# A change to a kernel

A Trainium2 kernel in raw Bass. Each change is traced through the code before it is run; then its result is given, and at the end why.

## The inputs

From the reference program:

~~~python
D_MODEL = 1024
BATCH = 1
SEQ = 512
DEPTH = 1
DILATED_GROUPS = ((128, 1), (512, 4), (2048, 16))
N_ATT_GROUPS = 3
ATT_HEADS_PER_GROUP = 4
ATT_HEAD_DIM = 128
ATT_WIDTH = N_ATT_GROUPS * ATT_HEADS_PER_GROUP * ATT_HEAD_DIM
ATT_OUT_WIDTH = ATT_HEADS_PER_GROUP * ATT_HEAD_DIM
ATT_Q_BLOCK = 128
ROPE_THETA = 500000.0
ROPE_DIMS = ATT_HEAD_DIM // 4
MLSTM_HEADS = 4
MLSTM_WIDTH = D_MODEL
MLSTM_HEAD_DIM = MLSTM_WIDTH // MLSTM_HEADS
MLSTM_CHUNK = 64
CONV_WIDTH = 4
D_FF = ((8 * D_MODEL // 3 + 127) // 128) * 128
RMS_EPS = 1e-6
COL_SIZES = (ATT_WIDTH, ATT_WIDTH, ATT_WIDTH, 2 * MLSTM_WIDTH, MLSTM_WIDTH, MLSTM_WIDTH,
             MLSTM_HEADS, MLSTM_HEADS, D_MODEL, D_MODEL)
IN_WIDTH = 3 * ATT_WIDTH + 4 * MLSTM_WIDTH + 2 * MLSTM_HEADS + 2 * D_MODEL
DEPTH_2 = 2
N_MIXERS = 2
N_HEADS = 16
HEAD_DIM = 64
N_KV_HEADS = 4
GROUP = N_HEADS // N_KV_HEADS
IDX_HEADS = 8
IDX_DIM = 64
TOPK_MAX = 256
Q_BLOCK = 128
ROPE_THETA_2 = 10000.0
CONV_WIDTH_2 = 3
def setup_inputs(seed=0):
    out = dict(first_inputs(seed))
    for name, value in second_inputs(seed + 1).items():
        if name != "x":
            out[name + "_2"] = value
    return out
def setup_inputs(seed=0):
    import zlib
    import numpy as np
    out = dict(_drawn_inputs(seed))
    spreads = {}
    factors = {'conv_b': 8.0,
     'mlstm_i_bias': 64.0,
     'ffn2_post_g': 3.201,
     'norm1_g_2': 6.359,
     'norm2_g_2': 8.0,
     'attn_q_norm_g_2': 8.0,
     'attn_k_norm_g_2': 8.0,
     'idx_k_ln_g_2': 8.0,
     'idx_k_ln_b_2': 8.0}
    for name, (base, spread) in spreads.items():
        noise = np.random.default_rng([zlib.crc32(name.encode()), seed]).standard_normal(out[name].shape)
        drawn = base * np.exp(spread * noise) if base else spread * noise
        out[name] = __import__('jax').numpy.asarray(drawn.astype(out[name].dtype))
    for name, factor in factors.items():
        out[name] = (out[name] * factor).astype(out[name].dtype)
    return out
~~~

## The kernel

This version passes the check below. Parts that the changes do not touch are left out, as marked.

~~~python
from contextlib import ExitStack
import numpy as np
import concourse.bass as bass
from concourse import mybir
F32 = mybir.dt.float32
F32R = mybir.dt.float32r
BF16 = mybir.dt.bfloat16
I32 = mybir.dt.int32
ALU = mybir.AluOpType
ACT = mybir.ActivationFunctionType
AX = mybir.AxisListType
P = 128
T = 512
D = 1024
DK = D // P
FF = 2816
FK = FF // P
EPS = 1e-6
NEG = -3.0e38
MASKED = -1.0e30
# ... lines 21 to 32 left out
STAGES = [
# ... lines 34 to 48 left out
def constants():
# ... lines 50 to 55 left out
    near, last = np.where(d >= 0, 0.0, MASKED), np.where(d <= 0, 0.0, MASKED)
# ... lines 57 to 75 left out
    turn = np.where(np.arange(32) < 16, -1.0, 1.0)[:, None]
# ... lines 77 to 80 left out
class Tally:
# ... lines 82 to 85 left out
    def tick(self, sem, *event, n=1):
        self.count[sem] += n
        if event:
            self.mark(sem, *event)
        return self.sems[sem], n
    def mark(self, sem, *event):
        assert event not in self.value, event
        self.value[event] = (sem, self.count[sem])
    def at(self, *event):
        return ("pe", 1) if self.known is None else self.known[event]
    def here(self, sem):
        return sem, self.count[sem]
class Waits:
    def __init__(self, engine, sems):
        self.engine, self.sems, self.made = engine, sems, {}
    def wait_ge(self, sem, value):
        if self.made.get(sem, 0) < value:
            self.made[sem] = value
            self.engine.wait_ge(self.sems[sem], value)
# ... lines 105 to 136 left out
PAIRED = FK // 2
# ... lines 138 to 142 left out
SUMS = {2: 0, 1: 1, 6: 2, 7: 3}
PLAIN = {5: (0, 1), 3: (1, 1), 4: (1, 0)}
# ... lines 145 to 154 stand in the diff
def weight_chunks(A):
    out, ring, users = [], [0], {}
# ... lines 157 to 177 left out
    def swiglu(wg, wu, wd):
        for n in range(FK):
            cols(wg, n * P)
            cols(wu, n * P)
        if wd is not None:
            second(wd, FK, "F")
    def by_products(f):
        first = len(out)
        for mul, i in LOADED:
            nk = len(steps_of(i))
            if (mul, i) in KEPT:
                put([(0, factor(A, f, mul, i))], nk, 512, ("S", i - 2), first + LOADED.index(KEPT[mul, i]))
            else:
                put([(0, factor(A, f, mul, i))], nk, 512)
# ... lines 192 to 207 left out
        cols(A["w_att_branch"][0], n * P, P, 0, 4)
    for n in range(DK):
# ... lines 210 to 216 stand in the diff
        cols(w, c0)
    for c in range(8):
        cols(w, c * P)
    second(A["attn_w_out_2"][0], DK, "D")
    swiglu(A["ffn_w_gate_2"][0], A["ffn_w_up_2"][0], None)
    by_products(2)
    w = A["conv_w_in_2"][0]
    for n in range(DK):
        for j in (1, 2, 0):
            cols(w, j * D + n * P)
    second(A["conv_w_out_2"][0], DK, "K")
    swiglu(A["ffn_w_gate_2"][1], A["ffn_w_up_2"][1], None)
# ... lines 229 to 235 stand in the diff
ANGLES, SINES = F2 + 30, F2 + 42
NORMED = {1: 4.0, 2: 1.0, 3: 4.0}
GATED = {4: (0, 0), 5: (0, 1), 6: (1, 0), 7: (1, 1)}
SHIFTED = {3: (0, 0), 4: (0, 1), 5: (1, 0), 6: (1, 1)}
def raw_part(m, j):
    _, nk, n, _, _ = m["plan"][j]
    return m["RAWD"][:, j % NRAW, 0:nk, :] if n == 512 else m["RAW"][:, j % NRAW, 0:nk, 0:n]
def weight_part(m, part, j):
    _, nk, n, slot, _ = m["plan"][j]
    if n != 512:
        return m[part][:, slot, 0:nk, 0:n]
    if slot in range(NSPL):
        return m[part + "r"][:, slot, 0:nk, :]
    if slot[0] == "S":
        return m["KEPT"][:, slot[1], ("WH", "WL").index(part), 0:nk, :]
    return m[part + slot[0]][:, slot[1], 0:nk, :]
S2, A21, A11, S3, S1, A12 = 1, 2, 4, 5, 6, 7
BANK = {2: 0, 4: 0, 1: 2, 7: 2, 6: 4, 5: 6, 3: 6}
def left(m, mul):
    U8, HX = m["U8R"], m["HX"]
    return {2: (U8[:, 3], U8[:, A21]), 6: (U8[:, 0], U8[:, S2]), 5: (HX[:, 0], U8[:, A11]), 1: (HX[:, 1], U8[:, S3]),
            4: (U8[:, 2], U8[:, S1]), 3: (U8[:, 3], U8[:, A12]), 7: (U8[:, 4], U8[:, 5])}[mul]
def left_ready(f, mul, j):
# ... lines 259 to 267 stand in the diff
def two_halves(ap):
    return ap.rearrange("p (b t) -> p b t", b=2)
def modulation(layer, c):
    row = {1: 0, 2: 1, 4: 2, 5: 3}.get(c // 2)
# ... lines 272 to 275 left out
def shift_column(m, r, k):
    layer, j = SHIFTED[r]
    c = 48 * layer + 24 * j + k
    return m["MOD"][:, c:c + 1]
SMALL = dict(near=(0, 8), far=(8, 16), spread=(16, 48), moved=(48, 56), least=(56, 60), part=(60, 68), sum=(68, 72),
# ... lines 281 to 302 left out
def prob_part(m, p, e):
    W = (PAIRS[p][0] + 1) * P
# ... lines 305 to 313 left out
def tensor_program(pe, t, m):
    w, at, tick, behind = Waits(pe, t.sems), t.at, t.tick, Behind()
    PS, C, TS, SETS = m["PS"], m["C"], m["TS"], m["SETS"]
# ... lines 317 to 327 left out
        for _ in range(4):
# ... lines 329 to 345 left out
        hi, lo, name = x
# ... lines 347 to 367 left out
    def turn(r, tb):
        for h in range(2):
            b = tb + 4 * h
            w.wait_ge(*at("y", r, tb, h))
            clear(b)
            for j in range(3):
                pe.transpose(PS[:, b, j * P:(j + 1) * P], m["Y"][:, tb % 2, h, j * P:(j + 1) * P], ident)
            pe.transpose(PS[:, b, 3 * P:4 * P], m["Y"][:, tb % 2, h, 3 * P:4 * P], ident).then_inc(*tick("pe", "tr", r, tb, h))
            free[b] = ("H", r, tb, h)
    def head(r, banks):
        i0 = at_i["chunk"]
        at_i["chunk"] += len(banks)
        def part(c, t0, nt):
# ... lines 381 to 407 left out
    def down(r, x, nk):
        hi, lo, name = x
# ... lines 410 to 412 left out
        def piece(e, tb, half):
            i, ts = i0 + half * n + e, slice(tb * P, (tb + 1) * P)
# ... lines 415 to 439 left out
        for tb in range(4):
# ... lines 441 to 453 left out
        for tb in range(2):
            for h in range(2):
                free[tb + 4 * h] = ("H", r, tb, h)
    def down_by_products(r, f):
# ... lines 458 to 460 left out
        def piece(mul, i, rows):
# ... lines 462 to 465 left out
            for row in rows:
# ... lines 467 to 469 left out
                elif i == 0:
                    w.wait_ge(*at({4: "second", 3: "sum", 7: "begun"}[mul], r, row))
                for e, j in enumerate(steps_of(i)):
                    ts = slice(row * P, row * P + P)
# ... lines 474 to 476 left out
                    pe.matmul(PS[:, b, :], lo[:, j, ts], wh[:, e, :], start=False, stop=False, skip_group_check=True)
                    ins = pe.matmul(PS[:, b, :], hi[:, j, ts], wl[:, e, :], start=False, stop=j == PAIRED - 1,
                                    skip_group_check=True)
            if rows[-1] == 1:
                ins.then_inc(*tick("pe", "mm", c))
                if i == 5:
                    t.mark("pe", "product", r, mul, 1)
            elif i == 5:
                ins.then_inc(*tick("pe", "product", r, mul, rows[-1]))
# ... lines 486 to 488 left out
        for i in (0, 1):
# ... lines 490 to 499 stand in the diff
            for h in range(2):
# ... lines 501 to 507 left out
    def ffn(f, r, between=None):
        head(r, [0, 1, 2])
        for n in range(FK):
            for u in range(2):
                if at_i["chunk"] <= (F1, F2, F3, F4)[f] + 2 * n + u:
# ... lines 513 to 519 stand in the diff
    h = (HH, HL, None)
    w.wait_ge(*at("c"))
    turn_vectors(0)
    turn(0, 0)
    turn(0, 1)
# ... lines 525 to 535 left out
        for _ in range(18):
# ... lines 537 to 550 left out
        for _ in range(4):
# ... lines 552 to 557 left out
        for tb in range(3):
# ... lines 559 to 581 left out
        for tb in range(4):
# ... lines 583 to 602 left out
        for tb in range(4):
# ... lines 604 to 615 left out
        for tb in range(4):
# ... lines 617 to 624 left out
        for n, turn in enumerate(TURNS):
# ... lines 626 to 648 left out
        for _ in range(5):
# ... lines 650 to 684 left out
        for tb in range(4):
# ... lines 686 to 701 left out
        for _ in range(2):
# ... lines 703 to 706 left out
        for tb in range(3):
# ... lines 708 to 788 left out
        for tb in range(3):
# ... lines 790 to 796 left out
        for _ in range(2):
# ... lines 798 to 804 left out
        for _ in range(3):
# ... lines 806 to 808 left out
    def indexer():
        while not {("qi", 0), ("qi", 1), ("qi", 2), ("qi", 3), "wi", "ki2"} <= known:
            yield
        for tb in BLOCKS[1:]:
            W, ts = (tb + 1) * P, slice(tb * P, (tb + 1) * P)
            for hh in range(9):
                if hh < 8:
# ... lines 816 to 819 left out
                    pe.matmul(PS[:, b, 0:W], QI[r, hh // 2, ts], KI[r, 0:W], start=True, stop=True).then_inc(
# ... lines 821 to 830 left out
        for tb in range(4):
# ... lines 832 to 847 left out
        for _ in range(5):
# ... lines 849 to 855 left out
        for tb in range(3):
# ... lines 857 to 863 left out
    def scores(p):
        tb, c = pairs[p]
        W = (tb + 1) * P
# ... lines 867 to 878 left out
        tb, c = pairs[p]
# ... lines 880 to 888 left out
        tb, c = pairs[p]
# ... lines 890 to 973 left out
def scalar_program(a, t, m):
    w, at, tick, here, behind = Waits(a, t.sems), t.at, t.tick, t.here, Behind()
    PS, C, TS, SETS, NB, Y = m["PS"], m["C"], m["TS"], m["SETS"], m["NB"], m["Y"]
# ... lines 977 to 979 left out
    def act(out, of, func, *event, **k):
        return a.activation(out, of, func, **k).then_inc(*tick("act", *event))
# ... lines 982 to 985 left out
        for _ in range(4):
# ... lines 987 to 1012 left out
        for _ in range(plan[i][1] // 2):
# ... lines 1014 to 1022 left out
    def col(c):
        return NB[:, c:c + 1]
    def square_x(r, tb):
        w.wait_ge(*at("x", r, tb))
        if tb > 1:
            w.wait_ge(*at("tr", r, tb - 2, 1))
# ... lines 1029 to 1039 stand in the diff
    def high_turned(r, tb):
        ts = slice(tb * P, (tb + 1) * P)
        for h in range(2):
            w.wait_ge(*at("tr", r, tb, h))
            ps = PS[:, tb + 4 * h, :].rearrange("p (k t) -> p k t", t=P)
            if r and r not in SHIFTED:
                act(HH[:, 4 * h:4 * h + 4, ts], ps, ACT.Copy, "H", r, tb, h, "hi")
                continue
            for j in range(4):
                k, event = 4 * h + j, ("H", r, tb, h, "hi") if j == 3 else ()
                if r:
                    act(HH[:, k, ts], ps[:, j, :], ACT.Identity, *event, bias=shift_column(m, r, k))
                else:
                    act(HH[:, k, ts], ps[:, j, :], ACT.Copy, *event, scale=vec(m, "ffn1_pre_g", k))
    def down(r, nk):
# ... lines 1055 to 1062 left out
        a.activation(col(24), eps, ACT.Sqrt).then_inc(*tick("act"))
# ... lines 1064 to 1075 left out
        for tb in range(2):
# ... lines 1077 to 1086 left out
        square_x(r, 3)
        high_turned(r, 2)
        high_turned(r, 3)
    def ffn(f, r):
        head()
        base = (F1, F2, F3, F4)[f]
        for n in range(FK):
# ... lines 1094 to 1096 left out
            s = TS[:, n % 2, :]
            w.wait_ge(*at("mm", base + 2 * n))
# ... lines 1099 to 1111 stand in the diff
    def down_by_products(r, f):
        i0 = at_i["chunk"]
        at_i["chunk"] += len(LOADED)
        behind.finish()
        U8, U8R = m["U8"], m["U8R"]
        def upto(mul, i):
            highs(i0 + LOADED.index((mul, i)))
        def near(i):
            w.wait_ge(*at("mm", i0 - 1))
            act(m["HX"][:, :, pair(i), :], U8[:, A11:S3 + 1, pair(i), :], ACT.Copy, "near", f, "hi", i)
        def later(i):
            w.wait_ge(*at("mm", i0 + LOADED.index((2, i))))
            act(U8R[:, 2:4, pair(i), :], U8[:, S1:A12 + 1, pair(i), :], ACT.Copy, "later", f, "hi", i)
# ... lines 1125 to 1132 stand in the diff
                act(m["ADA"][:, row, :], PS[:, row, :], ACT.Copy, "second", r, row)
        upto(2, 1)
# ... lines 1135 to 1156 left out
        last(0)
        later(5)
        upto(5, 2)
        last(1)
        upto(5, 3)
        last(2)
        upto(5, 4)
        second()
        last(3)
        upto(1, 4)
        last(4)
        upto(4, 0)
# ... lines 1169 to 1187 stand in the diff
    a.activation(col(24), eps, ACT.Sqrt).then_inc(*tick("act"))
    square_x(0, 0)
    square_x(0, 1)
# ... lines 1191 to 1195 left out
    square_x(0, 2)
    highs(2)
    high_turned(0, 2)
    square_x(0, 3)
# ... lines 1200 to 1202 left out
    def gates():
# ... lines 1204 to 1208 left out
        w.wait_ge(*here("act"))
        act(nz, nz, ACT.Exp, scale=-1.0)
        w.wait_ge(*here("act"))
        act(nz, nz, ACT.Ln, "nz", bias=C[0:4, C_ONE:C_ONE + 1])
        for _ in range(10):
# ... lines 1214 to 1216 left out
        for _ in range(6):
# ... lines 1218 to 1231 left out
        for _ in range(3):
# ... lines 1233 to 1264 left out
    def attention(hd, s, tok):
# ... lines 1266 to 1271 left out
        for tb in range(4):
# ... lines 1273 to 1284 left out
        part = small(m, "part")
        w.wait_ge(*at("part in", hd))
# ... lines 1287 to 1291 left out
        for n, turn in enumerate(TURNS):
# ... lines 1293 to 1307 left out
        for _ in range(5):
# ... lines 1309 to 1354 left out
        for _ in range(2):
# ... lines 1356 to 1385 left out
    first = [SETS[:, 0, 8, :], m["FG"][:, 0:T], m["FG"][:, T:2 * T]]
# ... lines 1387 to 1451 left out
        for _ in range(2):
# ... lines 1453 to 1457 left out
        for _ in range(3):
# ... lines 1459 to 1461 left out
    def indexer():
        while not {("qi", 0), ("qi", 1), ("qi", 2), ("qi", 3), "wi", "ki2"} <= known:
            yield
        rel, last = 0, None
        for tb in BLOCKS[1:]:
            W = (tb + 1) * P
            for hh in range(9):
                if hh < 8:
                    b = take_s()
                    w.wait_ge(*at("is", tb, hh))
                    if rel > 1:
                        w.wait_ge(*at("idx", tb if hh > 1 else last, (hh - 2) % 8))
# ... lines 1474 to 1477 left out
            last = tb
# ... lines 1479 to 1497 left out
        for _ in range(5):
            yield
        yield from rope(j, ("k", c))
        for _ in range(4):
# ... lines 1502 to 1524 left out
        tb, c = pairs[p]
# ... lines 1526 to 1529 left out
    def turned(p):
        W = (pairs[p][0] + 1) * P
# ... lines 1532 to 1617 left out
def vector_program(v, t, m):
    w, at, tick, here, behind = Waits(v, t.sems), t.at, t.tick, t.here, Behind()
    PS, C, TS, SETS, NB, Y, GP, GN = (m[n] for n in ("PS", "C", "TS", "SETS", "NB", "Y", "GP", "GN"))
# ... lines 1621 to 1623 left out
    def tt(out, x, y, op, *event):
        return v.tensor_tensor(out, x, y, op).then_inc(*tick("dve", *event))
    def ts(out, x, s1, s2, op0, op1, *event):
        return v.tensor_scalar(out, x, s1, s2, op0, op1).then_inc(*tick("dve", *event))
    def ts1(out, x, s1, op0, *event):
        return v.tensor_scalar(out, x, s1, None, op0).then_inc(*tick("dve", *event))
    def stt(out, x, s, y, op0, op1, *event):
        return v.scalar_tensor_tensor(out, x, s, y, op0, op1).then_inc(*tick("dve", *event))
    def copy(out, x, *event):
        return v.tensor_copy(out, x).then_inc(*tick("dve", *event))
    def recip(out, x, *event):
        return v.reciprocal(out, x).then_inc(*tick("dve", *event))
    def done():
        w.wait_ge(*here("dve"))
# ... lines 1638 to 1641 left out
        for _ in range(4):
# ... lines 1643 to 1667 left out
        for _ in range(plan[i][1] // 2):
# ... lines 1669 to 1682 left out
    def col(c):
        return NB[:, c:c + 1]
    def half_x(tb, h):
        return X[:, tb, h * 512:(h + 1) * 512]
    def tiles(r):
        T0, T1, GA = m["T0"], m["T1t"], m["GB" if r == 5 else "GA"]
        if r in GATED and r != 5:
            w.wait_ge(*at("gp", r))
# ... lines 1691 to 1699 left out
    def first_half(r):
        tiles(r)
        w.wait_ge(*at("gp", r))
        if r in NORMED:
            w.wait_ge(*at("fs", r, 0, 3))
            ts(NB[:, 4:8], NB[:, 0:4], NORMED[r] / D, NORMED[r] * EPS, ALU.mult, ALU.add, "fs bias", r)
        done()
        for tb in range(4):
# ... lines 1708 to 1713 left out
    def add(r, tb):
        if r in NORMED:
            w.wait_ge(*at("fs", r, 1, tb))
            tt(PS[:, 4 + tb, :], PS[:, 4 + tb, :], GP[:, 1, :], ALU.mult)
            w.wait_ge(*at("fstd", r, tb))
# ... lines 1719 to 1772 left out
        for tb in range(2):
# ... lines 1774 to 1783 left out
    def angles():
# ... lines 1785 to 1812 left out
        ts(m["COS"], pf, SIN_MAX, -SIN_MAX, ALU.min, ALU.max)
# ... lines 1814 to 1816 left out
        ts(m["SIN"], ang, SIN_MAX, -SIN_MAX, ALU.min, ALU.max, "angles")
    def ffn(f, r, between=None):
        head()
        base = (F1, F2, F3, F4)[f]
        for n in range(FK):
            for u in range(2):
                if at_i["chunk"] <= base + 2 * n + u:
                    fm()
# ... lines 1825 to 1831 stand in the diff
                if n % 2:
                    done()
                    tt(U8[:, S2, j, :], U8[:, S1, j, :], U8[:, A12, j, :], ALU.subtract)
                    tt(U8[:, S1, j, :], U8[:, S1, j, :], U8[:, A21, j, :], ALU.subtract)
                    done()
                    tt(U8[:, S3, j, :], U8[:, A12, j, :], U8[:, S1, j, :], ALU.subtract, "sums", f, j)
                    low_part(U8R[:, S2:A21 + 1, j, :], U8[:, S2:A21 + 1, j, :], U8R[:, 0:4:3, j, :], ("U", f, "hi", j), "U", f, j)
                continue
            if n > 1:
                w.wait_ge(*at("U", f, "hi", n - 2))
            tt(p, s, PS[:, bu, :], ALU.mult, "p", f, n)
            t.mark("dve", "ev", base + 2 * n + 1)
# ... lines 1844 to 1850 stand in the diff
    U8, U8R, E = m["U8"], m["U8R"], m["ADA"]
    def down_by_products(r, f):
        i0 = at_i["chunk"]
        at_i["chunk"] += len(LOADED)
# ... lines 1855 to 1861 stand in the diff
        def later(i):
            low_part(U8R[:, S1:A12 + 1, pair(i), :], U8[:, S1:A12 + 1, pair(i), :], U8R[:, 2:4, pair(i), :],
                     ("later", f, "hi", i), "later", f, i)
        def scaled(b, h):
# ... lines 1866 to 1871 stand in the diff
                w.wait_ge(*at("second", r, row))
                tt(E[:, row, :], E[:, row, :], PS[:, 6 + row, :], ALU.add, "sum", r, row)
        def taken_from_first():
            w.wait_ge(*at("product", r, 1, 1))
            done()
            for row in range(2):
                tt(E[:, row, :], PS[:, 2 + row, :], E[:, row, :], ALU.subtract, "difference", r, row)
        def onto_sixth():
            w.wait_ge(*at("gp", r))
            w.wait_ge(*at("product", r, 6, 1))
            done()
            for row in range(2):
                tt(PS[:, 4 + row, :], PS[:, 4 + row, :], E[:, row, :], ALU.add, "with six", r, row)
        def last(i):
# ... lines 1886 to 1894 stand in the diff
        upto(2, 2)
# ... lines 1896 to 1900 left out
        if r == 5:
            w.wait_ge(*at("gp", r))
# ... lines 1903 to 1919 left out
        last(0)
        upto(5, 2)
        later(5)
        upto(1, 2)
# ... lines 1924 to 1929 stand in the diff
        last(3)
# ... lines 1931 to 1933 left out
        last(4)
        upto(4, 1)
        taken_from_first()
# ... lines 1937 to 1975 stand in the diff
        if r == 7:
# ... lines 1977 to 2020 left out
        for _ in range(4):
# ... lines 2022 to 2026 left out
        for _ in range(4):
# ... lines 2028 to 2037 left out
        for _ in range(9):
# ... lines 2039 to 2048 left out
        for _ in range(3):
# ... lines 2050 to 2075 left out
    def attention(hd, s, tok):
# ... lines 2077 to 2079 left out
        moved, part, lowest = small(m, "moved"), small(m, "part"), small(m, "least")
# ... lines 2081 to 2117 left out
        w.wait_ge(*at("part", hd))
# ... lines 2119 to 2142 left out
        for tb in range(4):
# ... lines 2144 to 2162 left out
        for _ in range(5):
# ... lines 2164 to 2210 left out
        for _ in range(2):
# ... lines 2212 to 2224 left out
        for tb in range(3):
# ... lines 2226 to 2254 left out
    first = [SETS[:, 0, 8, :], m["FG"][:, 0:T], m["FG"][:, T:2 * T]]
    for n in range(DK):
        i, _ = side_fm()
# ... lines 2258 to 2264 left out
        i, _ = side_fm()
# ... lines 2266 to 2328 left out
        for _ in range(2):
# ... lines 2330 to 2338 left out
        for _ in range(3):
# ... lines 2340 to 2353 left out
        for tb in BLOCKS[1:]:
# ... lines 2355 to 2371 left out
    def choose():
        for tb in BLOCKS[1:]:
# ... lines 2374 to 2386 left out
            v.tensor_scalar(gt, sc, thr, None, ALU.is_gt, ALU.add, accum_out=cnt).then_inc(*tick("dve"))
# ... lines 2388 to 2427 left out
        for _ in range(5):
# ... lines 2429 to 2441 left out
    def probs(p):
        tb, c = pairs[p]
        W = (tb + 1) * P
        w.wait_ge(*at("rq done", c // 4))
        for e in range(2):
# ... lines 2447 to 2450 left out
            v.tensor_scalar(prob_part(m, p, e)[0], PS[:, 2 + e, 0:W], m["RQ"][:, col_:col_ + 1], None, ALU.mult, ALU.min,
                            accum_out=least(m, p, e)).then_inc(*tick("dve", "scored", p, e))
# ... lines 2453 to 2521 left out
        for _ in range(2):
# ... lines 2523 to 2549 left out
def pool_program(g, t, m):
    w, at, tick, here, behind = Waits(g, t.sems), t.at, t.tick, t.here, Behind()
    TS, A, VS, ADA, ASUM, CA = m["TS"], m["A"], m["VS"], m["ADA"], m["ASUM"], m["CA"]
    at_i = dict(loaded=0)
    def tt(out, x, y, op, *event):
        return g.tensor_tensor(out, x, y, op).then_inc(*tick("pool", *event))
# ... lines 2556 to 2565 left out
    def ada_sums(first, last):
        for a in range(first, last):
            for k in range(8):
                i = 8 * a + k
                src = ADA[:, i % 2, :]
                load_ada(i)
                load_ada(i + 1)
                w.wait_ge(*at("ada in", i))
                w.wait_ge(*at("ca"))
                if k == 0:
                    if a:
                        w.wait_ge(*at("ada mod", a - 1))
                        if modulation(0, (a - 1) % 12)[1] is not None:
                            w.wait_ge(*at("row", a - 1))
                    ts1(ASUM[:, :], src, CA[:, 0:1], ALU.mult, "ada step", i)
                else:
                    ts1(src, src, CA[:, k:k + 1], ALU.mult)
                    w.wait_ge(*here("pool"))
                    tt(ASUM[:, :], ASUM[:, :], src, ALU.add, "ada step", i)
            t.mark("pool", "ada sum", a)
            half, row = modulation(a // 12, a % 12)
            if row is not None:
                w.wait_ge(*at("ada mod", a))
                g.dma_start(m["rows"][row:row + 1, half * 512:(half + 1) * 512], ASUM[0:1, :]).then_inc(
                    *tick("row", "row", a, n=16))
    for s in range(1, 4):
        row = 0
        for j, (name, n) in enumerate(STAGES[s]):
            last = ("vs", s) if j == len(STAGES[s]) - 1 else ()
            if n == 1:
                g.dma_start(VS[row:row + 1, s, 0:64], A[name]).then_inc(*tick(f"vs{s}", n=16))
                g.dma_start(VS[row:row + 1, s, 64:128], A[name]).then_inc(*tick(f"vs{s}", *last, n=16))
            else:
                g.dma_start(VS[row:row + n, s, :], rows(A[name])).then_inc(*tick(f"vs{s}", *last, n=16))
# ... lines 2600 to 2602 left out
    ada_sums(0, 1)
    g.dma_start(m["C"][:, C_LOW:C_N], m["cst"][:, C_LOW:C_N]).then_inc(*tick("c2", "c2", n=16))
    ada_sums(1, 5)
    w.wait_ge(*at("mm", F1 + 62))
# ... lines 2607 to 2613 stand in the diff
    w.wait_ge(*at("mm", DSA - 1))
    cosT = m["COS"]
# ... lines 2616 to 2618 left out
    at_i.update(chunk=DSA + 3, split=DSA + 5, slow=False)
    plan = m["plan"]
    def lows(upto):
        while at_i["split"] <= upto:
            j = at_i["split"]
            at_i["split"] += 1
            if j in ON_POOL:
                w.wait_ge(*at("hi", j))
                tt(weight_part(m, "WL", j), raw_part(m, j), weight_part(m, "WH", j).bitcast(F32), ALU.subtract, "lo", j)
# ... lines 2628 to 2631 left out
        for _ in range(plan[i][1] // 2):
# ... lines 2633 to 2657 left out
        for _ in range(2):
# ... lines 2659 to 2661 left out
        for _ in range(3):
# ... lines 2663 to 2673 left out
        for _ in range(5):
# ... lines 2675 to 2702 left out
    for tile, n in ((k_tile, 2), (q_tile, 8)):
        for c in range(n):
            fm()
            gen = tile(c, take_x())
            next(gen)
            behind.work.append(gen)
# ... lines 2709 to 2721 stand in the diff
    def copy(k, ap):
        g.dma_start(sum_of(A, f, k), ap).then_inc(*tick(f"made{k // 3}", "made", f, k, "copied", n=16))
    def add(k, ap, *event):
# ... lines 2725 to 2742 stand in the diff
    if len(ap.shape) == 2:
        return ap.rearrange("a (r c) -> (a r) c", c=P)
    return ap.rearrange("a j (r c) -> (a j r) c", c=P)
def sync_program(sp, t, m):
    w, at, tick = Waits(sp, t.sems), t.at, t.tick
    A, VS, RAW, plan = m["A"], m["VS"], m["RAW"], m["plan"]
    def load(j):
# ... lines 2750 to 2756 stand in the diff
            k = ap.shape[1]
            out = raw_part(m, j) if n == 512 else RAW[:, j % NRAW, 0:nk, c0:c0 + k]
            sp.dma_start(out, ap if len(ap.shape) == 3 else ap.rearrange("(k p) n -> p k n", p=P)).then_inc(
                *tick(f"raw{j % NRAW}", *(("raw", j) if e == len(pieces) - 1 else ()), n=16))
    def all_tokens(name, r, out, row):
        sp.dma_start(out.rearrange("p h n -> p (h n)"), row.to_broadcast([P, D])).then_inc(*tick(name, name, r, n=16))
    def norm_gain(r, out):
        layer, j = SHIFTED[r]
        all_tokens("ga", r, out, A[("norm1_g_2", "norm2_g_2")[j]][layer:layer + 1, :])
    def tiles(r):
        if r in NORMED:
            all_tokens("gp", r, m["GP"], A[{1: "ffn1_post_g", 2: "mix_post_g", 3: "ffn2_post_g"}[r]])
# ... lines 2769 to 2777 left out
        if r in SHIFTED:
# ... lines 2779 to 2786 left out
            all_tokens("t1", r, m["T1t"], A["ada_b_2"][layer:layer + 1, c:c + D])
            if r != 5:
                norm_gain(r, m["GA"])
        elif r in NORMED:
# ... lines 2791 to 2798 left out
    sp.dma_start(m["X"][:, 2, :], A["x"][0, 2 * P:3 * P, :]).then_inc(*tick("x2", "x", 0, 2, n=16))
    load(2)
# ... lines 2801 to 2807 stand in the diff
            tiles(1)
        if j == BR2 + 8:
            w.wait_ge(*at("ML", 7))
# ... lines 2811 to 2817 stand in the diff
            w.wait_ge(*at("mask", BLOCKS[3]))
            tiles(4)
        if j == F3 + 49:
            w.wait_ge(*at("y", 4, 3, 1))
            w.wait_ge(*at("U", 2, PAIRED - 1))
            tiles(5)
        if j == COUT + 4:
            w.wait_ge(*at("y", 5, 3, 1))
            w.wait_ge(*at("CV", DK - 1))
            tiles(6)
        if j == F4 + 49:
            w.wait_ge(*at("y", 6, 3, 1))
            w.wait_ge(*at("U", 3, PAIRED - 1))
            tiles(7)
    def store(event, tb, h, *last):
        w.wait_ge(*at(*event))
        sp.dma_start(m["out"][0, tb * P:(tb + 1) * P, h * 512:(h + 1) * 512],
                     m["X"][:, tb, h * 512:(h + 1) * 512]).then_inc(*tick("out", *last, n=16))
    for tb in range(2):
        store(("part", 7, tb, 0), tb, 0)
    for tb in range(2):
        store(("x", 7, tb), tb, 1)
    for tb in range(2, 4):
# ... lines 2841 to 2844 left out
def build(nc, A, out, cst, cs_tab, fm_tab):
    with ExitStack() as ctx:
        base = 16512
        top = [base]
        def at(name, shape, dt, off):
            return nc.alloc_sbuf_tensor_at(name, shape, dt, offset=off)
# ... lines 2851 to 2857 left out
        mem = {}
        mem["X"] = new("X", [P, 4, D])
        ho = top[0]
# ... lines 2861 to 2902 left out
        over("U8", [P, 8, PAIRED, 256], F32, 0)
# ... lines 2904 to 2910 stand in the diff
            over("WH" + name, [P, 4, 2, 512], F32R, hi)
# ... lines 2912 to 2928 left out
        mem["NB"] = new("NB", [P, 25])
# ... lines 2930 to 2936 left out
        mem["FB"] = new("FB", [36, 1])
# ... lines 2938 to 2944 stand in the diff
        names = ["pe", "act", "dve", "pool", "c", "c2", "x0", "x1", "x2", "x3", "vs0", "vs1", "vs2", "vs3", "ib", "cs", "fm", "move", "pos", "out",
                 "ada0", "ada1", "made0", "made1", "rot0", "rot1", "row", "gp", "gn", "t0", "t1", "ga"] + [f"raw{i}" for i in range(NRAW)]
        sems = {n: ctx.enter_context(nc.semaphore(f"s_{n}")) for n in names}
# ... lines 2948 to 2991 left out
~~~

## The check

Each version is built for the chip and then run in the instruction-level simulator with its race detector on. The run must end, and the outputs must be finite and agree with the reference within bounds. A version can fail by a data race, a semaphore race, a deadlock, NaN or inf, wrong values, a read of memory that it has not written, or a refusal by the build. The simulator fills memory that was never written with NaN and refuses most reads of bytes that still belong to an earlier tile.

## Change 1, to the kernel above

~~~diff
--- before.py
+++ after.py
@@ -145,10 +145,10 @@
 def steps_of(i):
     return range(2 * i, min(2 * i + 2, PAIRED))
 def quarter(A, f, half, column):
-    w = A["ffn_w_down_2"][f - 2].rearrange("(j b p) n -> p j b n", b=2, p=P)
+    w = (A["ffn_w_down_2"][f - 2] if f > 1 else A["ffn2_w_down"][0]).rearrange("(j b p) n -> p j b n", b=2, p=P)
     return w[:, :, half, 512 * column:512 * column + 512]
 def sum_of(A, f, k):
-    return A["sums"][f - 2][k].rearrange("(j p) n -> p j n", p=P)
+    return A["sums"][f - 1][k].rearrange("(j p) n -> p j n", p=P)
 def factor(A, f, mul, i):
     ap = sum_of(A, f, SUMS[mul]) if mul in SUMS else quarter(A, f, *PLAIN[mul])
     return ap[:, 2 * i:2 * i + len(steps_of(i)), :]
@@ -210,7 +210,8 @@
         cols(w, 9736 + n * P)
         cols(A["w_mlstm_branch"][0], n * P)
     second(A["w_out"][0], DK, "W")
-    swiglu(A["ffn2_w_gate"][0], A["ffn2_w_up"][0], A["ffn2_w_down"][0])
+    swiglu(A["ffn2_w_gate"][0], A["ffn2_w_up"][0], None)
+    by_products(1)
     w = A["attn_w_in_2"][0]
     cols(w, 2048, 72)
     for c0 in (1536, 1664, 1792, 1920, 1280, 1408, 1024, 1152):
@@ -229,7 +230,7 @@
     by_products(3)
     return out
 F1, MIX, BR1, BR2, WOUT, F2, DSA, DOUT, F3, CONV, COUT, F4, CHUNKS = (
-    0, 66, 135, 151, 167, 175, 241, 258, 266, 352, 376, 384, 470)
+    0, 66, 135, 151, 167, 175, 261, 278, 286, 372, 396, 404, 490)
 ON_POOL = range(DSA + 5, DOUT + 2)
 FLUSH = (list(range(F1 + 8, F1 + 40, 7)) + list(range(MIX + 6, BR1 + 1, 7)) + [BR1 + 9, BR2 + 2, BR2 + 9]
          + list(range(F2 + 3, F2 + 40, 7)))
@@ -259,9 +260,11 @@
     if mul in (2, 6):
         return "U", f, j
     return {5: "near", 1: "near", 4: "later", 3: "later", 7: "last"}[mul], f, j // 2
-def fourth_sum(m, i):
+def fourth_sum(m, f, i):
+    if f == 1:
+        return m["TS"][:, 8:9, 0:256] if i == 5 else m["S4"][:, 2 * i:2 * i + 2, :]
     if i == 5:
-        return m["S4"][:, :, :]
+        return m["S4"][:, 0:1, :]
     return two_halves(m["ADA"][:, i, :] if i < 2 else (m["ASUM"][:, :], m["COS"], m["TS"][:, 8, :])[i - 2])
 def pair(i):
     return slice(2 * i, 2 * i + len(steps_of(i)))
@@ -490,10 +493,12 @@
             piece(7, i, (0, 1))
         for i in range(2, 6):
             piece(7, i, (0,))
-            if r < 7 and i in (3, 5):
+            if r in (5,) and i in (3, 5):
                 turn(r, i // 4)
         for i in range(2, 6):
             piece(7, i, (1,))
+            if r == 3 and i in (3, 5):
+                turn(r, i // 4)
         for b in range(8):
             free.pop(b, None)
         for tb in range(2):
@@ -513,7 +518,7 @@
                     fm(h, (2 * n) % 4 + u)
             if between and n == 3:
                 between()
-        if f > 1:
+        if f:
             down_by_products(r + 1, f)
         else:
             down(r + 1, (m["UH"], m["UL"], ("U", f)), FK)
@@ -1029,11 +1034,17 @@
         act(Y[:, tb % 2, :, :], X[:, tb, :].rearrange("p (h n) -> p h n", h=2), ACT.Square, accum_out=col(16 + tb))
         w.wait_ge(*here("act"))
         act(col(20 + tb), col(16 + tb), ACT.Sqrt, "xstd", r, tb, bias=eps, scale=1.0 / D)
+    def square_of(r, part, tb, b):
+        if (part, tb) != (0, 0):
+            w.wait_ge(*here("act"))
+        act(TS[:, 8, :], PS[:, b, :], ACT.Square, "fs", r, part, tb, accum_out=col(8 * part + tb))
     def square_f(r, tb):
         w.wait_ge(*at("f", r, 1, tb))
         if tb:
             w.wait_ge(*at("fs", r, 1, tb - 1))
         act(TS[:, 8, :], PS[:, 4 + tb, :], ACT.Square, "fs", r, 1, tb, accum_out=col(8 + tb))
+        deviation(r, tb)
+    def deviation(r, tb):
         w.wait_ge(*at("fs bias", r))
         w.wait_ge(*here("act"))
         act(col(12 + tb), col(8 + tb), ACT.Sqrt, "fstd", r, tb, bias=col(4 + tb), scale=NORMED[r] / D)
@@ -1099,13 +1110,13 @@
             if n > 1:
                 w.wait_ge(*at("p", f, n - 2))
             act(s, PS[:, (2 * n) % 4, :], ACT.Silu, "ev", base + 2 * n)
-            if f < 2:
+            if f == 0:
                 w.wait_ge(*at("p", f, n))
                 act(m["UH"][:, n, :], TS[:, 2 + n % 2, :], ACT.Copy, "U", f, "hi", n)
             elif n % 2:
                 w.wait_ge(*at("sums", f, n // 2))
                 act(m["U8R"][:, 0:4:3, n // 2, :], m["U8"][:, S2:A21 + 1, n // 2, :], ACT.Copy, "U", f, "hi", n // 2)
-        if f < 2:
+        if f == 0:
             down(r + 1, FK)
         else:
             down_by_products(r + 1, f)
@@ -1125,8 +1136,10 @@
         def last(i):
             w.wait_ge(*at("fourth", f, i))
             w.wait_ge(*at("mm", i0 + LOADED.index((5, i))))
-            act(U8R[:, 4, pair(i), :], fourth_sum(m, i), ACT.Copy, "last", f, "hi", i)
+            act(U8R[:, 4, pair(i), :], fourth_sum(m, f, i), ACT.Copy, "last", f, "hi", i)
         def second():
+            if r in SHIFTED:
+                w.wait_ge(*at("tiles", r))
             w.wait_ge(*at("last", f, 1))
             w.wait_ge(*at("product", r, 2, 1))
             for row in range(2):
@@ -1169,19 +1182,37 @@
         last(5)
         upto(4, 2)
         a.activation(col(24), eps, ACT.Sqrt).then_inc(*tick("act"))
+        if r in NORMED:
+            upto(3, 2)
+            w.wait_ge(*at("last", f, 5))
+            for row in range(2):
+                w.wait_ge(*at("begun", r, row))
+                square_of(r, 0, row, row)
         upto(7, 1)
         w.wait_ge(*at("last", f, 5))
         highs(i0 + len(LOADED) + 0)
         if r == 7:
             return
+        if r in NORMED:
+            for row in range(2):
+                w.wait_ge(*at("upper right", r, row))
+                square_of(r, 0, 2 + row, 6 + row)
+            for row in range(2):
+                w.wait_ge(*at("whole", r, row))
+                square_of(r, 1, row, 4 + row)
+                deviation(r, row)
         square_x(r, 0)
         square_x(r, 1)
         highs(i0 + len(LOADED) + 1)
         high_turned(r, 0)
         highs(i0 + len(LOADED) + 2)
         high_turned(r, 1)
-        square_x(r, 2)
-        square_x(r, 3)
+        for row in range(2):
+            if r in NORMED:
+                w.wait_ge(*at("product", r, 7, row))
+                square_of(r, 1, 2 + row, 2 + row)
+                deviation(r, 2 + row)
+            square_x(r, 2 + row)
         high_turned(r, 2)
         high_turned(r, 3)
     w.wait_ge(*at("c"))
@@ -1825,7 +1856,9 @@
             bu, s, p = (2 * n) % 4 + 1, TS[:, n % 2, :], TS[:, 2 + n % 2, :]
             w.wait_ge(*at("ev", base + 2 * n))
             w.wait_ge(*at("mm", base + 2 * n + 1))
-            if f > 1:
+            if f:
+                if between and n == 3:
+                    between()
                 j, out = n // 2, U8[:, S1:A12 + 1, n // 2, :] if n % 2 else U8[:, A21:A11 + 1:2, n // 2, :]
                 tt(out, two_halves(s), two_halves(PS[:, bu, :]), ALU.mult, "p", f, n)
                 t.mark("dve", "ev", base + 2 * n + 1)
@@ -1844,7 +1877,7 @@
             low_part(m["UL"][:, n, :], p, m["UH"][:, n, :], ("U", f, "hi", n), "U", f, n)
             if between and n == 3:
                 between()
-        if f < 2:
+        if f == 0:
             down(r + 1, FK)
         else:
             down_by_products(r + 1, f)
@@ -1855,7 +1888,11 @@
         behind.finish()
         def upto(mul, i):
             lows(i0 + LOADED.index((mul, i)))
+        def fourth(i):
+            tt(fourth_sum(m, f, i), U8[:, A11, pair(i), :], U8[:, S3, pair(i), :], ALU.subtract, "fourth", f, i)
         def near(i):
+            if f == 1:
+                fourth(i)
             w.wait_ge(*at("fourth", f, i))
             low_part(U8R[:, A11:S3 + 1, pair(i), :], U8[:, A11:S3 + 1, pair(i), :], m["HX"][:, :, pair(i), :],
                      ("near", f, "hi", i), "near", f, i)
@@ -1866,6 +1903,14 @@
             return tt(PS[:, b, :], PS[:, b, :], GP[:, h, :], ALU.mult)
         def onto(tb, h, b, *event):
             tt(half_x(tb, h), half_x(tb, h), PS[:, b, :], ALU.add, *event)
+        def normed_onto(tb, h0, b0, h1, b1):
+            w.wait_ge(*at("fs", r, 1, tb))
+            scaled(b1, h1)
+            w.wait_ge(*at("fstd", r, tb))
+            recip(col(12 + tb), col(12 + tb))
+            done()
+            stt(half_x(tb, h0), PS[:, b0, :], col(12 + tb), half_x(tb, h0), ALU.mult, ALU.add)
+            stt(half_x(tb, h1), PS[:, b1, :], col(12 + tb), half_x(tb, h1), ALU.mult, ALU.add, "x", r, tb)
         def fifth_added():
             w.wait_ge(*at("product", r, 5, 1))
             for row in range(2):
@@ -1886,9 +1931,10 @@
             w.wait_ge(*at("last", f, "hi", i))
             w.wait_ge(*at("mm", i0 + LOADED.index((1, i))))
             w.wait_ge(*at("fourth", f, i))
-            tt(U8R[:, S3, pair(i), :], fourth_sum(m, i), U8R[:, A11, pair(i), :].bitcast(F32), ALU.subtract, "last", f, i)
-        done()
-        tt(fourth_sum(m, 5), U8[:, A11, pair(5), :], U8[:, S3, pair(5), :], ALU.subtract, "fourth", f, 5)
+            tt(U8R[:, S3, pair(i), :], fourth_sum(m, f, i), U8R[:, A11, pair(i), :].bitcast(F32), ALU.subtract, "last", f, i)
+        done()
+        if f > 1:
+            fourth(5)
         upto(2, 1)
         near(0)
         upto(6, 1)
@@ -1924,6 +1970,7 @@
         last(1)
         upto(7, 3)
         tiles(r)
+        t.mark("dve", "tiles", r)
         upto(1, 3)
         last(2)
         upto(5, 5)
@@ -1937,39 +1984,64 @@
         last(5)
         upto(4, 2)
         upto(4, 3)
-        onto_sixth()
-        upto(4, 4)
-        done()
-        for row in range(2):
-            scaled(4 + row, 1)
-        upto(4, 5)
-        done()
-        for row in range(2):
-            onto(row, 1, 4 + row)
+        if r in NORMED:
+            w.wait_ge(*at("gp", r))
+        else:
+            onto_sixth()
+            upto(4, 4)
+            done()
+            for row in range(2):
+                scaled(4 + row, 1)
+            upto(4, 5)
+            done()
+            for row in range(2):
+                onto(row, 1, 4 + row)
         upto(3, 1)
         w.wait_ge(*at("product", r, 4, 1))
         for row in range(2):
             tt(PS[:, 2 + row, :], PS[:, row, :], E[:, row, :], ALU.add, "begun", r, row)
         upto(3, 2)
         done()
+        if r in NORMED:
+            upto(3, 3)
         for row in range(2):
+            if r in NORMED:
+                w.wait_ge(*at("fs", r, 0, row))
             scaled(row, 0)
         upto(3, 4)
         done()
-        for row in range(2):
-            onto(row, 0, row, "part", r, row, 0)
+        if r not in NORMED:
+            for row in range(2):
+                onto(row, 0, row, "part", r, row, 0)
         upto(7, 1)
         w.wait_ge(*at("product", r, 3, 1))
-        for row in range(2):
-            scaled(6 + row, 1)
-        done()
-        for row in range(2):
-            onto(row, 1, 6 + row, "x", r, row)
-        for row in range(2):
-            onto(2 + row, 1, 6 + row, "part", r, 2 + row, 1)
+        if r in NORMED:
+            for row in range(2):
+                tt(E[:, row, :], E[:, row, :], PS[:, 6 + row, :], ALU.add, "upper right", r, row)
+            w.wait_ge(*at("product", r, 6, 1))
+            for row in range(2):
+                done()
+                tt(PS[:, 4 + row, :], PS[:, 4 + row, :], E[:, row, :], ALU.add, "whole", r, row)
+            w.wait_ge(*at("fs", r, 0, 3))
+            ts(NB[:, 4:8], NB[:, 0:4], NORMED[r] / D, NORMED[r] * EPS, ALU.mult, ALU.add, "fs bias", r)
+            for row in range(2):
+                normed_onto(row, 0, row, 1, 4 + row)
+            for row in range(2):
+                scaled(6 + row, 1)
+        else:
+            for row in range(2):
+                scaled(6 + row, 1)
+            done()
+            for row in range(2):
+                onto(row, 1, 6 + row, "x", r, row)
+            for row in range(2):
+                onto(2 + row, 1, 6 + row, "part", r, 2 + row, 1)
         lows(i0 + len(LOADED) - 1)
         def seventh(row):
             w.wait_ge(*at("product", r, 7, row))
+            if r in NORMED:
+                normed_onto(2 + row, 1, 6 + row, 0, 2 + row)
+                return
             scaled(2 + row, 0)
             done()
             onto(2 + row, 0, 2 + row, "x", r, 2 + row)
@@ -2607,7 +2679,12 @@
     g.dma_start(m["CS1"][0:32, :], m["cs_tab"]).then_inc(*tick("cs", "cs", n=16))
     g.dma_start(m["FMT"][:, :], m["fm_tab"][:, 0:3 * T]).then_inc(*tick("fm", "fm", n=16))
     g.dma_start(m["MOVE"][:, :], m["fm_tab"][:, 3 * T:4 * T]).then_inc(*tick("move", "move", n=16))
-    ada_sums(5, 20)
+    ada_sums(5, 8)
+    first_sums = make_sums(g, tick, lambda *event: w.wait_ge(*at(*event)), A, 1)
+    for a in range(8, 20):
+        if a % 2 == 0:
+            next(first_sums)
+        ada_sums(a, a + 1)
     w.wait_ge(*at("y", 2, 3, 1))
     g.dma_start(m["POSI"][:, :], A["positions_2"][0:1, :].to_broadcast([P, T])).then_inc(*tick("pos", "pos", n=16))
     ada_sums(20, 24)
@@ -2709,13 +2786,15 @@
             if (tile, c) == (q_tile, 3):
                 behind.work.append(early())
     behind.finish()
+    next(first_sums, None)
     for f in (2, 3):
-        make_sums(g, tick, lambda *event: w.wait_ge(*at(*event)), A, f)
+        for _ in make_sums(g, tick, lambda *event: w.wait_ge(*at(*event)), A, f):
+            pass
     U8 = m["U8"]
     def fourth_sums(f):
         for i in range(5):
             w.wait_ge(*at("sums", f, 2 * i + 1))
-            tt(fourth_sum(m, i), U8[:, A11, pair(i), :], U8[:, S3, pair(i), :], ALU.subtract, "fourth", f, i)
+            tt(fourth_sum(m, f, i), U8[:, A11, pair(i), :], U8[:, S3, pair(i), :], ALU.subtract, "fourth", f, i)
     fourth_sums(2)
     fourth_sums(3)
 def make_sums(g, tick, wait, A, f):
@@ -2725,18 +2804,24 @@
         g.dma_start(sum_of(A, f, k), ap, accum_op=ALU.add).then_inc(*tick(f"made{k // 3}", "made", f, k, *event, n=16))
     copy(0, quarter(A, f, 0, 0))
     copy(3, quarter(A, f, 0, 0))
+    yield
     wait("made", f, 0, "copied")
     add(0, quarter(A, f, 1, 0))
     wait("made", f, 3, "copied")
     add(3, quarter(A, f, 0, 1))
+    yield
     wait("made", f, 0)
     copy(1, sum_of(A, f, 0))
+    yield
     wait("made", f, 1, "copied")
     add(1, quarter(A, f, 0, 1))
+    yield
     wait("made", f, 1)
     copy(2, sum_of(A, f, 1))
+    yield
     wait("made", f, 2, "copied")
     add(2, quarter(A, f, 1, 1))
+    yield
     wait("made", f, 2)
     wait("made", f, 3)
 def rows(ap):
@@ -2750,7 +2835,7 @@
         pieces, nk, n, _, _ = plan[j]
         if j >= NRAW:
             w.wait_ge(*at("lo", j - NRAW))
-        for f, first in ((2, F3 + 2 * FK), (3, F4 + 2 * FK)):
+        for f, first in ((1, F2 + 2 * FK), (2, F3 + 2 * FK), (3, F4 + 2 * FK)):
             if 0 <= j - first < len(LOADED) and LOADED[j - first][0] in SUMS:
                 w.wait_ge(*at("made", f, SUMS[LOADED[j - first][0]]))
         for e, (c0, ap) in enumerate(pieces):
@@ -2801,7 +2886,7 @@
     sp.dma_start(m["X"][:, 3, :], A["x"][0, 3 * P:4 * P, :]).then_inc(*tick("x3", "x", 0, 3, n=16))
     for j in range(3, CHUNKS):
         load(j)
-        if j == F3 + 2 * FK + 8:
+        if j == F3 + 2 * FK + 11:
             w.wait_ge(*at("gate", 5))
             norm_gain(5, m["GB"])
         if j == F1 + 20:
@@ -2811,7 +2896,7 @@
             tiles(2)
         if j == F2 + 49:
             w.wait_ge(*at("y", 2, 3, 1))
-            w.wait_ge(*at("U", 1, FK - 1))
+            w.wait_ge(*at("U", 1, PAIRED - 1))
             w.wait_ge(*at("angles"))
             tiles(3)
         if j == DOUT + 3:
@@ -2904,7 +2989,7 @@
         over("U8R", [P, 8, PAIRED, 256], F32R, 0)
         over("KEPT", [P, 4, 2, 2, 512], F32R, 0)
         mem["HX"] = at("HX", [P, 2, PAIRED, 256], F32R, ho)
-        mem["S4"] = at("S4", [P, 1, 256], F32, ho + 2 * 4 * PAIRED * 256)
+        mem["S4"] = at("S4", [P, 10, 256], F32, ho + 2 * 4 * PAIRED * 256)
         over("CVH", [P, 8, T], F32R, 0)
         over("CVL", [P, 8, T], F32R, 16384)
         for name, hi, lo in (("F", 0, 45056), ("W", 16384, 32768), ("D", 0, 16384), ("K", 32768, 49152)):
@@ -2938,7 +3023,7 @@
         mem["PS"] = ctx.enter_context(nc.psum_tensor("PS", [P, 8, 512], F32))
         mem["rows"] = nc.dram_tensor("mod_rows", (8, D), F32, kind="Internal").ap()
         A = dict(A, sums=[[nc.dram_tensor(f"sum{f}{k}", (PAIRED * P, 512), F32, kind="Internal").ap() for k in range(4)]
-                          for f in (2, 3)])
+                          for f in (1, 2, 3)])
         mem["A"], mem["out"], mem["cst"], mem["cs_tab"], mem["fm_tab"] = A, out, cst, cs_tab, fm_tab
         mem["plan"] = weight_chunks(A)
         assert len(mem["plan"]) == CHUNKS
~~~

### Trace

1. Hunks in order.
 - `quarter`/`sum_of`: f=1 reads `ffn2_w_down`; sums index is f-1.
 - `weight_chunks`: FFN 2 gets `by_products(1)`; constants shift by 20.
 - `fourth_sum`: f=1 uses `S4` rows and `TS[8]`.
 - PE: turns of r=3 move into the row-1 pieces of product 7.
 - ACT: `square_of`, `deviation`, a wait on `tiles`, squares of banks 0,1,6,7,4,5,2,3.
 - DVE: a `between` call added under `if f:`, `fourth` in `near`, `normed_onto`, a normed branch.
 - Pool: `make_sums` becomes a generator, interleaved with `ada_sums`.
 - Sync: waits on `made` for f=1, the gain load at +11, `U` index `PAIRED - 1`.
 - Build: `S4` grows to 10 rows; 12 DRAM sums.

2. Chunk count. FFN 3 spans 286 to 372, which is 86 = 44 + 42, so `LOADED` has 42 entries. FFN 2 is now 175 to 261, also 86. The later differences 17, 8, 86, 24, 8, 86 are unchanged and end at 490. The assertion on `CHUNKS` holds.

3. Sums. `for f in (1, 2, 3)` builds indices 0..2, and `f - 1` matches. 2816 rows are 11·2·128, so the rearrange is legal.

4. Generator. The loop calls `next` at a = 8,10,12,14,16,18: six calls. The yields stand after both first copies, after the two adds, then after copy 1, add 1, copy 2, add 2: six. The seventh call, `next(first_sums, None)`, runs the final waits. Each DMA on `made0` waits for the previous one, values 16 to 96, so no mixed increment can satisfy a wait. The accumulating DMAs are issued from Pool, the SWDGE path, which the Trainium skill's DMA page requires, and each waits for its predecessor on the same bytes. Can sync starve? All six steps precede Pool's `wait_ge(*at("y", 2, 3, 1))`, so FFN 2's loads find their sums made.

5. `S4` bytes. HX is 2·11·256·4 = 22528 bytes at `ho`; `S4` adds 10·1024 = 10240, ending at `ho`+32768. HH and HL of 8·512 fp32 each would fill exactly 32768. Pairs 0..4 use rows 0:2 to 8:10; pair 5 uses `TS[:, 8:9, 0:256]`, shape [P,1,256], equal to `pair(5)` = 10:11.

6. Does `fourth(0)` overwrite HL while gate/up matmuls read it? DVE at n=21 has waited `mm` base+43, the last of them. That closes it. `near` then waits `fourth` before overwriting A11 and S3.

7. `TS[8]` reuse. DVE writes it in `fourth(5)`, ACT copies it in `last(5)`, DVE subtracts it in "last" 5. ACT's `square_of` follows `w.wait_ge(*at("last", f, 5))`. Ordered.

8. E is `ADA`, which Pool also streams ada weights through, up to a=23. Can ACT's `second` write it too soon? `FLUSH` has 5 + 10 + 3 + 6 = 24 points, the last at F2+38, matching 24 vectors. If those are the ada matmuls, the PE use of vector 23 waits for the final ASUM, which follows Pool's last ADA read; `product` 2 comes later on PE. Matmuls complete in program order. The flush body is left out; the count supports this order.

9. Removing `onto_sixth` removes a `done()` between "difference" and "begun". The Trainium skill's VectorE page says DRAIN does not make a same-engine read-after-write safe. Is E stale in "begun"? "begun" waits `product` 4 row 1. PE needs the lows of (4,2)..(4,5), which DVE issues after `taken_from_first`, since that follows `upto(4, 1)`. Their DVE count exceeds that of "difference", so PE's wait carries the order back to DVE.

10. Skipped `upto(4, 4)` and `upto(4, 5)`: `upto(3, 1)` follows before the product 4 wait and advances through them, if product 4 precedes product 3 in `LOADED`. That list is left out, but the order of calls agrees.

11. Arithmetic. Before, (row, h1) received bank 4+row holding P6+E, plus bank 6+row. Now E += bank 6+row, then bank 4+row += E: same sum. Lower right stays bank 6+row, lower left bank 2+row, upper left bank row. The accumulators cover cols 0..3 and 8..11, each token block once per half. `fs bias` reads 0:4 after `fs` 0,3, and ACT's first `deviation` waits for it.

12. Bank conflicts. ACT squares bank 0 after "begun" 0 while DVE reads bank 1. DVE scales bank row only after `fs` 0,row. Banks 6,7 are squared after "upper right" and scaled after `fs` 0,3. Banks 4,5 are squared after "whole" row and scaled after `fs` 1,row. Bank 2 is squared after `product` 7,0. All separated.

13. Self-dependencies. "upper right" to "whole" has `done()`. `normed_onto` waits `fs` (hence "whole"), then `fstd`, then `done()` after the reciprocal, before both `stt`. Each `stt` has one PSUM tensor input. `square_of` waits on ACT's own count before reusing `TS[8]`.

14. Cycle through high work? ACT stops at `upto(3, 2)` for "begun"; DVE issues "begun" before `upto(3, 3)`, so (3,3) is not required first. DVE's `fs` 0,3 wait needs only "upper right", already issued.

15. The `tiles` wait in `second`: DVE issues `tiles(r)` after `last(1)` and `upto(7, 3)`. ACT has done `last(1)` and `upto(5, 4)` by then. It holds if (7,3) precedes (5,4); DVE puts `upto(7, 3)` before `upto(1, 3)` and `upto(5, 5)`, which fits.

16. Turns. PE turns block 0 into banks 0 and 4 after `y` 3,0, which follows "x" 3,0 and so the last reads of both banks. That `x` does not need product 7. ACT squares bank 2 only after `high_turned(r, 1)`; if DVE placed `seventh(0)` before `y` of block 1, a cycle would form. Those DVE lines are left out; the old ACT order, turned 0 and 1 before `square_x` 2, agrees with both `y` first.

17. A `between` call at n=3 now stands before the U8 write. The scratch of `angles` is left out, so an overlap with U8 slots cannot be settled. Sync's gain load at +11 only relaxes its wait, and `U`,1,10 exists.

18. Weighing. No printed line shows a fault. The riskiest new access is E in "begun" without `done()`, closed by `w.wait_ge(*at("product", r, 4, 1))` through PE's wait on later lows. Residual risk lies in the unseen `angles` scratch and the DVE order after `seventh`. The forecast is a pass.

Verdict before the run: it passes the check (chance of passing: 73 in 100).

### Result

The version passed the check. It also gave the right result on a Trainium2 chip.

## Why change 1 passed

A near version failed with a data race:

~~~text
PsumBankConflict: PSUM bank conflict (core 0): Activation READ(PS) and the earlier DVE READ(PS) both use PSUM bank 0, partitions 0-31, and nothing orders them: the earlier instruction is DVE instruction #967 and engine Activation is only synchronized with DVE instructions through #964.
Prior Instruction I-7325 : DVE TensorTensor wait:S[s_pe]>=420 out=[dt.float32@PS_set+1024:[[4096, 128], [1, 512]]] in=[dt.float32@PS_set:[[4096, 128], [1, 512]], dt.float32@ADA_119_set:[[1024, 128], [1, 512]]] op=AluOpType.add  update:S[s_dve]++1
[cut]
~~~

From that version to this one:

~~~diff
--- before.py
+++ after.py
@@ -1186,7 +1186,7 @@
             upto(3, 2)
             w.wait_ge(*at("last", f, 5))
-            w.wait_ge(*at("product", r, 4, 1))
-            square_of(r, 0, 0, 0)
-            square_of(r, 0, 1, 1)
+            for row in range(2):
+                w.wait_ge(*at("begun", r, row))
+                square_of(r, 0, row, row)
         upto(7, 1)
         w.wait_ge(*at("last", f, 5))
@@ -1195,7 +1195,7 @@
             return
         if r in NORMED:
-            w.wait_ge(*at("product", r, 3, 1))
-            square_of(r, 0, 2, 6)
-            square_of(r, 0, 3, 7)
+            for row in range(2):
+                w.wait_ge(*at("upper right", r, row))
+                square_of(r, 0, 2 + row, 6 + row)
             for row in range(2):
                 w.wait_ge(*at("whole", r, row))
@@ -2018,5 +2018,5 @@
         if r in NORMED:
             for row in range(2):
-                tt(E[:, row, :], E[:, row, :], PS[:, 6 + row, :], ALU.add)
+                tt(E[:, row, :], E[:, row, :], PS[:, 6 + row, :], ALU.add, "upper right", r, row)
             w.wait_ge(*at("product", r, 6, 1))
             for row in range(2):
~~~

The place most likely to break is ACT's early squaring of banks that DVE still reads. In code that both branches share, DVE builds "begun" with `tt(PS[:, 2 + row, :], PS[:, row, :], E[:, row, :], ALU.add, "begun", r, row)`, which reads bank `row`. ACT then squares that same bank. This version makes ACT execute `w.wait_ge(*at("begun", r, row))` first.

The near version had only `w.wait_ge(*at("product", r, 4, 1))` there, which orders ACT behind PE but not behind the DVE add that waits for the same product. Its message fits exactly: DVE #967 is an add whose output starts at element 1024 (bank 2) and whose inputs are PS at bank 0 and `ADA`, so it is "begun" for row 0. ACT was synchronized only through #964. That two reads conflict is stated by the message, and the Trainium skill's PSUM page says that ScalarE and VectorE reads of one bank and quadrant collide.

Banks 6 and 7 likely had the same gap, since the "upper right" add carried no event. The message does not name that pair. It is now closed by `w.wait_ge(*at("upper right", r, row))`.

In the other direction, DVE waits for `"fs", r, 0, row` before scaling banks 0 and 1, for `"fs", r, 0, 3` before banks 6 and 7, and for `"fs", r, 1, tb` inside `normed_onto`.

The trace in hindsight. Step 12 decided it: it pairs ACT's square of bank 0 with "begun" and banks 6 and 7 with "upper right", the two waits that separate this version from the near one.

Step 14 is false in "needs only "upper right"": before those squares ACT must also pass `upto(7, 1)` and `highs(i0 + len(LOADED) + 0)`.

Step 13 is false for the first square in "`square_of` waits on ACT's own count": (0, 0) skips that wait, and `w.wait_ge(*at("last", f, 5))` covers `TS[8]` instead.

Steps 8, 10, 15, 16 and 17 rested on left-out lines or a guess. The pass shows that no deadlock or race was reported from them, without confirming the assumed orders.

To carry over. When ACT starts reading a PSUM bank in place, check that it waits for DVE's last read of that bank and not only for the matmul that filled it, and that DVE's next access waits for ACT.
